# A change to a kernel

A Trainium2 kernel in raw Bass. Each change is traced through the code before it is run; then its result is given, and at the end why.

## The inputs

From the reference program:

~~~python
D_MODEL = 1024
BATCH = 1
SEQ = 256
DEPTH = 1
GRID_W = 64
CTX_LEN = 256
A_HEADS = 8
A_HEAD_DIM = 64
D_A = A_HEADS * A_HEAD_DIM
LORA_W = 64
LORA_A = 64
LORA_G = 128
B_HEADS = 8
B_HEAD_DIM = 64
D_B = B_HEADS * B_HEAD_DIM
WIN_H = 8
WIN_W = 16
N_EXPERTS = 16
N_GROUPS = 4
EXPERTS_PER_GROUP = N_EXPERTS // N_GROUPS
TOP_K = 2
D_EXPERT = 512
RMS_EPS = 1e-6
GN_EPS = 64e-5
IN_SPLITS = (D_A, D_A, D_A, 2 * LORA_W, 2 * LORA_A, LORA_G, D_B, D_B, D_B, D_MODEL, D_MODEL)
IN_COLS = sum(IN_SPLITS)
IN_OFFSETS = tuple(int(o) for o in np.cumsum(IN_SPLITS)[:-1])
DEPTH_2 = 2
HEAD_DIM = 64
Q_BLOCK = 128
MIX_W = 256
N_BRANCH = 4
SB_HEADS = 4
NSA_HEADS = 4
NSA_GATES = 3
CMP_LEN = 32
CMP_STRIDE = 16
SEL_LEN = 64
SEL_TOPK = 16
WINDOW = 512
RET_HEADS = 4
RET_CHUNK = 128
GLA_HEADS = 4
GLA_DK = 32
GLA_DV = 64
GLA_LOWRANK = 16
GLA_TAU = 16.0
GLA_CHUNK = 64
PEER_HEADS = 8
N_KEYS = 128
N_EXPERTS_2 = N_KEYS * N_KEYS
PEER_TOPK = 16
PEER_QDIM = 256
PEER_BLOCK = 128
LN_EPS = 1e-5
def setup_inputs(seed=0):
    out = dict(first_inputs(seed))
    for name, value in second_inputs(seed + 1).items():
        if name != "x":
            out[name + "_2"] = value
    return out
def setup_inputs(seed=0):
    import zlib
    import numpy as np
    out = dict(_drawn_inputs(seed))
    spreads = {}
    factors = {'rw_w_lora_b': 4.612,
     'rw_k_a': 3.291,
     'rw_ln_g': 3.457,
     'rw_ln_b': 5.805,
     'na_q_g': 6.798,
     'na_k_g': 8.0,
     'na_rpb': 3.301,
     'nsa_cmp_pos_2': 5.32,
     'ret_gn_g_2': 26.851,
     'ret_gn_b_2': 25.591,
     'gla_w_alpha_2': 4.84,
     'gla_b_alpha_2': 8.0,
     'gla_norm_g_2': 24.931,
     'nsa_cmp_wk_2': 3.187}
    for name, (base, spread) in spreads.items():
        noise = np.random.default_rng([zlib.crc32(name.encode()), seed]).standard_normal(out[name].shape)
        drawn = base * np.exp(spread * noise) if base else spread * noise
        out[name] = jnp.asarray(drawn.astype(out[name].dtype))
    for name, factor in factors.items():
        out[name] = (out[name] * factor).astype(out[name].dtype)
    return out
~~~

## The kernel

This version passes the check below. Parts that the changes do not touch are left out, as marked.

~~~python
from contextlib import ExitStack
import numpy as np
import concourse.bass as bass
from concourse import mybir
F32 = mybir.dt.float32
F32R = mybir.dt.float32r
U32 = mybir.dt.uint32
I32 = mybir.dt.int32
ALU = mybir.AluOpType
ACT = mybir.ActivationFunctionType
AX = mybir.AxisListType.X
P = 128
# ... lines 13 to 23 left out
PAIRS = NH // 2
CH = 64
# ... lines 26 to 52 left out
        self.bank = [ctx.enter_context(nc.psum_tensor(f"bank{i}", [P, 512], F32)) for i in range(8)]
# ... lines 54 to 111 left out
    S = Stage(nc, name)
# ... lines 113 to 125 left out
    before = [max((i for i in range(j) if home[i] == home[j]), default=None) for j in range(len(jobs))]
# ... lines 127 to 354 left out
        S.link(dve, dve.scalar_tensor_tensor(out=gain[:, ks, :], in0=mod[:, KT + 2 * j:KT + 2 * j + 2, :], scalar=1.0,
                                             in1=C.v["norm1_g"][:, ks].unsqueeze(2).broadcast_to([P, 2, 2]),
                                             op0=ALU.add, op1=ALU.mult), "first_gain")
# ... lines 358 to 367 left out
    bank = C.bank
# ... lines 369 to 466 left out
    half = lambda i: slice(CH * i, CH * i + CH)
# ... lines 468 to 546 left out
def delta(C, Z, W, B):
    nc = C.nc
    STEPS = 4
    stages = [Stage(nc, f"delta{n}") for n in range(STEPS)]
    UN = 2 * NH
    SQ = 5
    CC = 2
    bank = C.bank
# ... lines 555 to 558 left out
    def lat(n, d):
        return slice(P * tile(n, d) - CTX, P * tile(n, d) - CTX + P)
    def half(i):
        return slice(CH * i, CH * i + CH)
    def cols(h):
        return slice(HD * h, HD * h + HD)
    def units(a, d):
        return a[:, d * NH:(d + 1) * NH]
    F = W["first"]
    qr, btok, ktok = F["qr"], B["btok"], B["ktok"]
    bb, kn = [F["bb"]] + 3 * [B["bb"]], [F["kn"]] + 3 * [B["kn"]]
    ein, eneg, tmp = F["ein"], F["eneg"], B["tmp"]
    X, MP, RQ, NT, FT, HB, ZT, SH = B["X"], B["MP"], B["RQ"], B["NT"], B["FT"], B["HB"], B["ZT"], B["SH"]
    V, yT = Z["v"], W["y"]
    groups = [(d, p) for d in range(2) for p in range(PAIRS)]
    NG = len(groups)
    quads = ((0, 0), (1, 1), (0, 1), (1, 0))
    def unit(d, p, i, c):
        return d * NH + 2 * p + (i ^ c)
    xbank = lambda d, q, j: bank[(2, 3, 0, 1)[2 * q + j]]
    mbank = lambda d, j: bank[6 - 2 * d + j]
    rbank = lambda s, b: bank[((0, 1, 2, 3, 4, 5, 0, 1), (4, 5, 0, 1, 2, 3, 4, 5), (4, 5, 0, 1, 2, 3, 4, 5))[s][b] if s < 3
                              else b]
    batch = lambda b: slice(2 * groups[b - b % 2][1] + groups[b][0] * NH + b % 2,
                            2 * groups[b - b % 2][1] + groups[b][0] * NH + b % 2 + 3, 2)
    def lies(i, s, c):
        return c ^ (i & (s - 1) & 1) if s else c
    tbank = lambda t: bank[(0, 1, 6, 7, 2, 3)[t]]
    gbank = lambda d: bank[2 + d]
    lbank = lambda d: bank[6 + d]
    turns = [(0, "b"), (0, "k"), (0, "q"), (1, "q"), (1, "b"), (1, "k")]
    token_turn = lambda d: turns.index((d, "b")) + 1
    now = lambda n, i: (2 * n + i) % 3
    chunk = lambda i, d: i if d == 0 else 1 - i
    with nc.Block() as block:
        @block.tensor
        def _(pe):
            def taken(n, s, b):
                if s < SQ:
                    pe.wait_ge(stages[n]["power"], s * NG + b + 1)
                pe.wait_ge(stages[n]["summed"], s * NG + b + 1)
            def project(n):
                S = stages[n]
                for d in range(2):
                    r = half(d)
                    pe.wait_ge(stages[n - 1]["masked"], 2)
                    product(pe, bank[6 + d][:, :], [(Z["lw"][r, tok(n, d)], W["wb"][r, :]),
                                                    (C.sq["ones"][r, :], W["w0"][r, :])]).then_inc(S["wl"], 1)
            def rates(n):
                S = stages[n]
                for d in range(2):
                    r = half(d)
                    taken(n - 1, 0, 3)
                    for p in range(PAIRS):
                        ins = product(pe, gbank(d)[:, p * P:(p + 1) * P],
                                      [(W["ab"][r, p * P:(p + 1) * P], Z["la"][r, tok(n, d)])])
                    ins.then_inc(S["al"], 1)
            def logs(n):
                S = stages[n]
                for d, side in enumerate(SIDES):
                    pe.wait_ge(S["sig"], d + 1)
                    pe.wait_ge(stages[n - 1]["w_out"], d + 1)
                    pe.wait_ge(stages[n - 1]["tok_q"], d + 1)
                    for p in range(PAIRS):
                        ins = pe.matmul(lbank(d)[:, p * P:(p + 1) * P], W["sig"][:, d, p * P:(p + 1) * P],
                                        C.sq[side + "_in"], start=True, stop=True)
                    ins.then_inc(S["logs"], 1)
            for step in range(STEPS):
                S = stages[step]
                latent = step >= 2
                last = step + 1 == STEPS
                for d in range(2):
                    if step:
                        pe.wait_ge(S["operands"], d + 1)
                    elif d:
                        pe.wait_ge(S["first"], 4)
                    if step and d:
                        if latent and step > 2:
                            pe.wait_ge(stages[step - 1]["y"], 2)
                        else:
                            pe.wait_ge(stages[step - 1]["hb"], 8)
                    for q in range(2):
                        if d:
                            pe.wait_ge(S["x"], 2 * q + 2)
# ... lines 643 to 649 stand in the diff
                                    at = (p % 2) * 256 + n * 128
                                    out = xbank(d, q, i ^ c)[half(c), at:at + 128]
                                    query = qr[half(i), d, p, :].rearrange("p (a c t) -> p a c t", a=2, c=CC)[:, :, c, :]
                                    if latent:
                                        pe.matmul(out.rearrange("p (a t) -> p a t", a=2), src[half(i), d, p, half(c)],
                                                  query, start=True, stop=True)
                                    else:
                                        pe.matmul(out[:, 0:CH], src[half(i), d, p, half(c)], query[:, 0, :],
                                                  start=True, stop=True)
                            for i, c in quads:
                                ins = pe.matmul(mbank(d, i ^ c)[half(c), p * CH:(p + 1) * CH], qr[half(i), d, p, half(c)],
                                                bb[step][half(i), d, p, half(c)], start=True, stop=True)
                        ins.then_inc(S["pairs"], 1)
                if not last:
                    project(step + 1)
                def products():
                    for d in range(2):
                        if not last:
                            pe.wait_ge(stages[step + 1]["sig"], d + 1)
                        for p in range(PAIRS):
                            for i, c in quads:
                                u = unit(d, p, i, c)
                                ins = pe.matmul(bank[6 + d][half(c), cols(u % NH)], X[half(c), u, 2, :],
                                                V[half(c), tile(step, d), cols(2 * p + i)], start=True, stop=True)
                        ins.then_inc(S["w"], 1)
                def turn_tokens():
                    for n, (d, what) in enumerate(turns):
                        pe.wait_ge(S["tails"], 2 * d + 2)
                        if n >= 4:
                            taken(step, 1, 5)
                        elif n >= 2:
                            pe.wait_ge(S["w_out"], n - 1)
                        else:
                            taken(step, 1, 3)
                        for p in range(PAIRS):
                            src = {"b": tmp[:, d, p, :], "k": eneg[:, d, p, :], "q": qr[:, d, p, 0:P]}[what]
                            ins = pe.transpose(tbank(n)[:, p * P:(p + 1) * P], src, C.sq["ident"])
                        ins.then_inc(S["turned"], 1)
                def emptied(s, b):
                    if s == 0:
                        if b == 7:
                            taken(step, 0, 1)
                    elif b == 7 and s < 3:
                        taken(step, s, 1)
                    elif s == 1:
                        if b < 5:
                            taken(step, 0, b + 4)
                        elif not last:
                            pe.wait_ge(stages[step + 1]["a"], 2)
                    elif s == 2:
                        if b == 1:
                            taken(step, 1, 7)
                        else:
                            pe.wait_ge(S["tok"], b - 1)
                    elif s == 3:
                        if b < 7:
                            taken(step, 2, b + 2)
                        else:
                            pe.wait_ge(S["w_out"], 2)
                            pe.wait_ge(S["tok_q"], 2)
                            if not last:
                                pe.wait_ge(stages[step + 1]["decays"], 4)
                def square_round(s, k):
                    powers = ([(1, 0, 0)] if s < SQ else []) + ([(0, 1, 1)] if s < SQ - 1 else []) + \
                             ([(2, 3, 2)] if s else [])
                    for q in range(2):
                        for left, right, at in powers:
                            for i in range(2):
                                u = groups[2 * k + q][0] * NH + 2 * groups[2 * k + q][1] + i
                                out = rbank(s, 2 * k + i)[:, q * 192 + at * CH:q * 192 + (at + 1) * CH]
                                for c in range(CC):
                                    h, to = half(lies(i, s, c)), half(lies(i, min(s + 1, SQ), c))
                                    part = lambda n: X[h, u, 0, :] if s == 0 and n == 1 else MP[h, u, n, :]
                                    ins = pe.matmul(out[to], part(left), part(right), start=True, stop=True)
                    ins.then_inc(S["round"], 1)
                for s in range(SQ + 1):
                    for k in range(NG // 2):
                        if s == 0:
                            pe.wait_ge(S["start"], groups[2 * k][0] + 1)
                            pe.wait_ge(S["x"], 8)
# ... lines 730 to 741 left out
                for b in range(4):
# ... lines 743 to 748 left out
                    for u in range(4 * b, 4 * b + 4):
                        for c in range(CC):
# ... lines 751 to 755 left out
                for d in range(2):
                    for p in range(PAIRS):
                        for i, c in quads:
# ... lines 759 to 762 left out
                for d in range(2):
                    for p in range(PAIRS):
                        for i, c in quads:
# ... lines 766 to 769 left out
                for d in range(2):
                    for p in range(PAIRS):
                        for i, c in quads:
# ... lines 773 to 793 left out
                if latent:
                    for d in range(2):
                        for p in range(PAIRS):
                            for i, c in quads:
# ... lines 798 to 802 left out
                if latent:
                    for d in range(2):
                        for p in range(PAIRS):
                            for i, c in quads:
# ... lines 807 to 812 left out
                    ins.then_inc(S["y_own"], 1)
                    pe.wait_ge(S["zt"], 4)
                    pe.wait_ge(S["hb"], 8)
                    for d in range(2):
                        pe.wait_ge(S["state"], d + 1)
                        for p in range(PAIRS):
                            for c in range(CC):
# ... lines 820 to 834 left out
        def _(pool):
# ... lines 836 to 838 left out
            for step in range(STEPS):
# ... lines 840 to 845 left out
                for d in range(2):
                    for c in range(CC):
# ... lines 848 to 858 left out
                        pool.wait_ge(S["turned"], token_turn(d))
                        for p in range(PAIRS):
                            pool.tensor_scalar(tmp[:, d, p, :], W["a"][:, d, p, :], C.v["k_a"][:, p:p + 1],
                                               C.v["one_minus_k_a"][:, p:p + 1], ALU.mult, ALU.add)\
                                .then_inc(after["rate"], 1)
                        pool.wait_ge(after["rate"], PAIRS * (d + 1))
                        pool.tensor_tensor(B["kn"][:, d, :, :], tmp[:, d, :, :], Z["k"][:, :, tok(step + 1, d)], ALU.mult)\
                            .then_inc(after["keys"], 1)
                if step < 2:
                    continue
                pool.wait_ge(S["operands"], 2)
                if step > 2:
                    pool.wait_ge(stages[step - 1]["y_state"], 2)
                pool.tensor_copy(ZT[:, :, :, :], qr[:, :, :, P:2 * P]).then_inc(S["queries"], 1)
        @block.scalar
        def _(act):
            def sigmoids(n):
                S = stages[n]
                for d in range(2):
                    act.wait_ge(S["wl"], d + 1)
                    act.activation(W["sig"][:, d, :], bank[6 + d][:, :], ACT.Sigmoid).then_inc(S["sig"], 1)
            def gains(n):
                S = stages[n]
                for d in range(2):
                    act.wait_ge(S["al"], d + 1)
                    if n > 1:
                        act.wait_ge(stages[n - 1]["operands"], d + 1)
                    for p in range(PAIRS):
                        ins = act.activation(W["a"][:, d, p, :], gbank(d)[:, p * P:(p + 1) * P], ACT.Sigmoid,
                                             bias=C.v["a0"][:, 4 * d + p:4 * d + p + 1])
                    ins.then_inc(S["a"], 1)
            def decays(n):
                S = stages[n]
                for d in range(2):
                    act.wait_ge(S["logs"], d + 1)
                    act.wait_ge(stages[n - 1]["whole"], 4)
                    for dst, scale in ((ein, 1.0), (eneg, -1.0)):
                        act.activation(dst[:, d, :, :].rearrange("p a c -> p (a c)"), lbank(d)[:, :], ACT.Exp,
                                       scale=scale).then_inc(S["decays"], 1)
            for step in range(STEPS):
                S = stages[step]
                latent = step >= 2
                last = step + 1 == STEPS
                if not last:
                    sigmoids(step + 1)
                for s in range(SQ):
                    to, of = (slice(0, 2), slice(0, 2)) if s < SQ - 1 else (slice(3, 4), slice(2, 3))
                    for b in range(NG):
                        act.wait_ge(S["round"], s * (NG // 2) + b // 2 + 1)
                        if b % 2:
                            act.wait_ge(S["summed"], s * NG + b)
                        act.activation(MP[:, batch(b), to, :], rbank(s, b)[:, 0:384]
                                       .rearrange("p (u a t) -> p u a t", u=2, a=3)[:, :, of, :], ACT.Copy)\
                           .then_inc(S["power"], 1)
                    if s == 2 and not last:
                        decays(step + 1)
                    if s == 0 and not last:
                        gains(step + 1)
                        if step:
                            act.wait_ge(stages[0]["table"], step)
                        act.activation(B["table"], C.eps[3], ACT.Exp).then_inc(stages[0]["table"], 1)
                    if s == 1:
                        for n, (d, what) in enumerate(turns):
                            if what != "q":
                                act.wait_ge(S["turned"], n + 1)
                                act.activation((btok if what == "b" else ktok)[:, d, :], tbank(n)[:, :], ACT.Copy)\
                                   .then_inc(S["tok"], 1)
                for b in range(1, NG, 2):
                    act.wait_ge(S["round"], SQ * (NG // 2) + b // 2 + 1)
                    act.activation(MP[:, batch(b), 3, :], rbank(SQ, b)[:, 0:384]
                                   .rearrange("p (u a t) -> p u a t", u=2, a=3)[:, :, 2, :], ACT.Copy).then_inc(S["power"], 1)
                for b in range(4):
                    act.wait_ge(S["solved"], b + 1)
                    act.activation(NT[:, 4 * b:4 * b + 4, :], bank[b][:, :].rearrange("p (u t) -> p u t", u=4), ACT.Copy,
                                   scale=-1.0).then_inc(S["nt"], 1)
                act.wait_ge(S["added"], 1)
                for i in range(2):
                    for d in range(2):
                        c, of = chunk(i, d), slice(d * 256, (d + 1) * 256)
                        for h in range(2):
# ... lines 939 to 949 stand in the diff
            def operands(n, d):
                S = stages[n]
                parts = lambda a: a.rearrange("p a (c t) -> p a c t", c=CC)
                query, key, grown = parts(qr[:, d, :, 0:P]), parts(W["kk"][:, :, tok(n, d)]), parts(ein[:, d, :, :])
                edge, inner, outer = ((slice(0, 1), slice(1, CH), slice(0, CH - 1)) if d == 0 else
                                      (slice(CH - 1, CH), slice(0, CH - 1), slice(1, CH)))
                dve.wait_ge(S["decays"], 2 * d + 2)
                dve.wait_ge(stages[n - 1]["turned"], 6)
                dve.tensor_copy(query[:, :, :, edge], key[:, :, :, edge]).then_inc(S["made"], 1)
                dve.tensor_tensor(query[:, :, :, inner], key[:, :, :, inner], grown[:, :, :, outer], ALU.mult)\
                   .then_inc(S["made"], 1)
                if n >= 2:
                    if n > 2:
                        dve.wait_ge(stages[n - 1]["queries"], 1)
                    dve.tensor_tensor(qr[:, d, :, P:2 * P], Z["r"][:, :, lat(n, d)], ein[:, d, :, :], ALU.mult)\
                       .then_inc(S["made"], 1)
                dve.wait_ge(S["keys"], d + 3)
                dve.tensor_tensor(kn[n][:, d, :, :], kn[n][:, d, :, :], eneg[:, d, :, :], ALU.mult)\
                   .then_inc(S["made"], 1)
                dve.wait_ge(S["made"], (4 if n >= 2 else 3) * (d + 1))
                S.link(dve, dve.tensor_tensor(bb[n][:, d, :, :], bb[n][:, d, :, :], eneg[:, d, :, :], ALU.mult), "operands")
            first_operands(stages[0], dve, F, W["kk"], 1)
            for step in range(STEPS):
                S = stages[step]
                latent = step >= 2
                last = step + 1 == STEPS
                def whole(d):
                    return ein[:, d, :, CH - 1 if d == 0 else 0:P:CH]
                def tails(d):
                    decay = whole(d).unsqueeze(3).broadcast_to([P, PAIRS, CC, CH])
                    parts = lambda a: a[:, d, :, :].rearrange("p a (c t) -> p a c t", c=CC)
                    dve.tensor_tensor(parts(tmp), parts(bb[step]), decay, ALU.mult).then_inc(S["tails"], 1)
                    dve.tensor_tensor(parts(eneg), parts(kn[step]), decay, ALU.mult).then_inc(S["tails"], 1)
                w = 2 if latent else 1
                for d in range(2):
                    for q in range(2):
                        dve.wait_ge(S["pairs"], 2 * d + q + 1)
                        for j in range(2):
                            u = d * NH + 4 * q + j
                            dve.tensor_tensor(X[:, u:u + 3:2, :, :].rearrange("p u (n a) t -> p u n a t", n=2)[:, :, :, 0:w, :],
                                              xbank(d, q, j)[:, :].rearrange("p (u n a t) -> p u n a t", u=2, n=2, a=2)
                                              [:, :, :, 0:w, :],
                                              C.masks[:, 2 * d:2 * d + w, :].unsqueeze(1).unsqueeze(1)
                                              .broadcast_to([P, 2, 2, w, CH]), ALU.mult).then_inc(S["x"], 1)
                    for j in range(2):
                        dve.tensor_tensor(units(MP, d)[:, j::2, 0, :],
                                          mbank(d, j)[:, 0:256].rearrange("p (a t) -> p a t", a=PAIRS),
                                          C.masks[:, 2 * (1 - d), :].unsqueeze(1).broadcast_to([P, PAIRS, CH]), ALU.mult)\
                           .then_inc(S["masked"], 1)
                    dve.wait_ge(S["x"], 4 * d + 4)
                    dve.wait_ge(S["masked"], 2 * d + 2)
                    dve.tensor_tensor(units(MP, d)[:, :, 3, :], C.masks[:, 4, :].unsqueeze(1).broadcast_to([P, NH, CH]),
                                      units(X, d)[:, :, 0, :], ALU.subtract).then_inc(S["start"], 1)
                def advance_sums(s, b):
                    dve.wait_ge(S["round"], s * (NG // 2) + b // 2 + 1)
                    if s < SQ and b % 2 == 0:
                        dve.wait_ge(S["power"], s * NG + b + 1)
                    of = rbank(s, b)[:, 0:384].rearrange("p (u a t) -> p u a t", u=2, a=3)
                    if s == SQ:
                        ins = dve.tensor_copy(MP[:, batch(b), 3, :], of[:, :, 2, :])
                    elif s in (0, SQ - 1):
                        ins = dve.tensor_tensor(MP[:, batch(b), 2, :], of[:, :, 0, :],
                                                C.masks[:, 4, :].unsqueeze(1).broadcast_to([P, 2, CH]), ALU.add)
                    else:
                        ins = dve.tensor_tensor(MP[:, batch(b), 2:4, :], of[:, :, 0:3:2, :],
                                                C.masks[:, 4:6, :].unsqueeze(1).broadcast_to([P, 2, 2, CH]), ALU.add)
                    ins.then_inc(S["summed"], 1)
                def query_out(d, pieces):
                    n = turns.index((d, "q"))
                    dve.wait_ge(S["turned"], n + 1)
                    for j in pieces:
                        to = units(RQ, d)[:, :, 0:CH].rearrange("p (a j) t -> p a j t", j=2)[:, :, j, :]
                        of = tbank(n)[:, :].rearrange("p (a i c) -> p a i c", a=PAIRS, i=2)
                        dve.tensor_copy(to[half(0)], of[half(0), :, j, :])
                        ins = dve.tensor_copy(to[half(1)], of[half(1), :, 1 - j, :])
                    if j == 1:
                        ins.then_inc(S["tok_q"], 1)
                for b in range(NG):
                    advance_sums(0, b ^ 1)
                for d in range(2):
                    tails(d)
                if not step:
                    dve.wait_ge(S["tails"], 4)
                for d in range(2):
                    dve.wait_ge(S["w"], d + 1)
                    dve.tensor_copy(units(RQ, d)[:, :, CH:2 * CH], bank[6 + d][:, :].rearrange("p (h t) -> p h t", h=NH))\
                       .then_inc(S["w_out"], 1)
                dve.wait_ge(S["start"], 2)
                for s in range(1, SQ):
                    for b in range(NG):
                        advance_sums(s, b ^ 1)
                        if s == 2 and b in (1, 3):
                            query_out(1, [b // 2])
                    if s == 1:
                        query_out(0, [0, 1])
                for b in range(0, NG, 2):
                    advance_sums(SQ, b)
                if not last:
                    for d in range(2):
                        operands(step + 1, d)
                dve.wait_ge(S["factor"], 1)
                dve.wait_ge(S["whole"], 4)
                for i in range(2):
                    for d in range(2):
                        c = chunk(i, d)
                        for h in range(2):
                            f = FT[half(h), c, d, :, :].rearrange("p a t -> p (a t)")
                            dve.tensor_tensor(f, f, bank[6 + (h ^ c)][half(h), d * 256:(d + 1) * 256], ALU.add)\
                               .then_inc(S["ft"], 1)
                def state(i):
                    for d in range(2):
                        c = chunk(i, d)
                        dve.wait_ge(S["hb"], 4 * i + 4)
                        dve.wait_ge(S["advanced"], 2 * i + d + 1)
                        dve.tensor_tensor(SH[:, now(step, i + 1), d, :, :].rearrange("p a t -> p (a t)"), bank[d][:, 0:256],
                                          HB[:, c, d * 256:(d + 1) * 256], ALU.add).then_inc(S["state"], 1)
                state(0)
                if latent:
                    dve.wait_ge(S["z"], 1)
                    dve.wait_ge(S["queries"], 1)
                    for i, c in quads:
                        dve.tensor_tensor(ZT[half(i), :, :, half(c)], ZT[half(i), :, :, half(c)],
                                          bank[2 + (i ^ c)][half(i), :].rearrange("p (d a t) -> p d a t", d=2, a=PAIRS),
                                          ALU.add).then_inc(S["zt"], 1)
# ... lines 1074 to 1080 stand in the diff
                                          bank[4 + d][:, :].rearrange("p (a t) -> p a t", a=PAIRS), ALU.add)\
                           .then_inc(S["y"], 1)
                    dve.wait_ge(S["y"], 2)
        @block.gpsimd
        def _(pool):
            pool.wait_ge(stages[3]["pairs"], 1)
            pool.wait_ge(stages[3]["power"], 1)
            pool.wait_ge(stages[3]["masked"], 1)
            stages[0].close(C)
            stages[1].close(C)
            C.sweep()
    stages[2].close(C)
    stages[3].close(C)
def close(C, A, Z, y, ya, yb, gates, xT, mod, g2, h2, rw, router):
    nc = C.nc
    S = Stage(nc, "close")
    bank = C.bank
    PAIR = KT // 2
    two = lambda a, n: a[:, n:n + 2, :].rearrange("p a t -> p (a t)")
    gate = lambda i, b: two(gates, i * KT + 2 * b)
    work = gates[:, KT:2 * KT, :]
    rk, vT, sq = Z["q"], Z["kb"][:, 0:2, :], Z["kb"][:, 2:4, :]
    vT2 = vT.rearrange("p a (b c) -> p (a b) c", b=2)
    with ExitStack() as local:
        sb = lambda name, shape, dt=F32: local.enter_context(nc.sbuf_tensor(name, shape, dt))
        pick, back, root = sb("y_pick", [P, 12, ROWS1]), sb("y_back", [NH, PAIRS, P]), sb("y_root", [NH, SEQ])
        mh = sb("close_halves", [P, 2, KT, SEQ], F32R)
        apart = sb("close_apart", [P, 80])
        w2 = sb("close_weights", [P, 4, 2, TILE // 2], F32R)
        rstd, acc = sb("close_rstd", [P, SEQ]), sb("close_squares", [P, SEQ])
        proj = lambda i, m: C.ring[:, 2 * (1 - i) + m // 4, :].rearrange("p (k c) -> p k c", k=PAIRS)\
            [:, :, P * (m % 4):P * (m % 4) + P]
        out_tile = lambda n: C.ring[:, (4 + n) % RING, :]
        with nc.Block() as block:
            @block.sync
            def _(sp):
                for n in range(4):
                    sp.dma_start(C.ring[:, n, :], A["proj_ab"][(n + 2) % 4]).then_inc(S[f"proj{n}"], 16)
                    if not n:
                        for dst, src in ((pick[:, :, :], A["head_pick"]), (back[:, :, :], A["head_back"][0:NH, 0:PAIRS, :])):
                            sp.dma_start(dst, src).then_inc(S["small"], 16)
                for n in range(4):
                    if n >= 2:
                        sp.wait_ge(S["pair"], 2 * (n - 1))
                    sp.dma_start(out_tile(n), A["w_out"][n]).then_inc(S[f"out{n}"], 16)
                for dst, src in router:
                    sp.dma_start(dst, src).then_inc(S["router"], 16)
                sp.wait_ge(S["router"], 16 * len(router))
            @block.tensor
            def _(pe):
                for n in range(2):
                    pe.wait_ge(S["ya"], n + 1)
                    pe.matmul(bank[6 + n][:, :], C.sq["head_ones"], two(ya, 2 * n), start=True, stop=True)\
                      .then_inc(S["sum"], 1)
                pe.wait_ge(S["rk"], PAIRS)
                for n in range(2):
                    ins = pe.matmul(bank[4 + n][:, :], C.sq["head_ones"], two(rk, 2 * n), start=True, stop=True)
                ins.then_inc(S["rk_sum"], 1)
                def pair(i, b):
                    if b % 2 == 0:
                        pe.wait_ge(S[f"proj{2 * (1 - i) + b // 2}"], 16)
                    src = yb if i else ya
                    for m in (2 * b, 2 * b + 1):
                        w = proj(i, m)
                        ins = product(pe, bank[b % 2 if i else b][:, (m % 2) * SEQ:(m % 2) * SEQ + SEQ],
                                      [(w[:, k, :], src[:, k, :]) for k in range(PAIRS)])
                    ins.then_inc(S["pair"], 1)
                pe.wait_ge(S["v"], 2)
                pair(1, 0)
                pe.wait_ge(S["small"], 32)
                pe.wait_ge(S["squares"], 2)
                for p in range(PAIRS):
                    ins = pe.matmul(bank[6][0:NH, 0:SEQ], pick[:, p, 0:NH], sq[:, p // 2, (p % 2) * SEQ:(p % 2) * SEQ + SEQ],
                                    start=(p == 0), stop=(p == PAIRS - 1))
                ins.then_inc(S["square_sum"], 1)
                pair(1, 1)
                pe.wait_ge(S["inverse"], 1)
                for p in range(PAIRS):
                    ins = pe.matmul(bank[6 + p // 2][:, (p % 2) * SEQ:(p % 2) * SEQ + SEQ], back[:, p, :], root[:, :],
                                    start=True, stop=True)
# ... lines 1161 to 1322 left out
    S = Stage(nc, "na")
# ... lines 1324 to 1449 left out
    S = Stage(nc, "moe")
# ... lines 1451 to 1485 left out
        at = sb("r_at", [P, TT])
# ... lines 1487 to 1912 left out
def first_block(C, A, xT, consts):
    nc = C.nc
    with ExitStack() as outer:
# ... lines 1916 to 1927 left out
        with ExitStack() as mid:
# ... lines 1929 to 2067 left out
            with ExitStack() as local:
                sl = lambda name, shape: local.enter_context(nc.sbuf_tensor(name, shape, F32))
                W = {"kk": kk, "a": sl("w_a", [P, 2, PAIRS, P]), "sig": sl("w_sig", [P, 2, NH * HD]),
# ... lines 2071 to 2115 left out
    S = Stage(nc, f"mix{l_}")
# ... lines 2117 to 2133 left out
    bank = C.bank
# ... lines 2135 to 2138 left out
    half = lambda i: slice(CH * i, CH * i + CH)
# ... lines 2140 to 2823 left out
    S = Stage(nc, f"peer{l_}")
    NB = 4
    PAIR = KT // 2
    bank = C.bank
# ... lines 2828 to 2891 left out
        use = [place[:j + 1].count(place[j]) for j in range(ROWS)]
# ... lines 2893 to 3521 left out
def layer(C, A, l_, xT, E, out):
    nc = C.nc
    with ExitStack() as outer:
# ... lines 3525 to 3527 left out
        V = {name: v2[:, at:at + n] for name, (at, n) in VEC2_AT.items()}
# ... lines 3529 to 3555 left out
        for name, (at, n) in VEC_AT.items():
# ... lines 3557 to 3614 left out
    for name, (at, n) in VEC_AT.items():
# ... lines 3616 to 3700 left out
        for name, (at, n) in VEC2_AT.items():
# ... lines 3702 to 3717 left out
~~~

## The check

Each version is built for the chip and then run in the instruction-level simulator with its race detector on. The run must end, and the outputs must be finite and agree with the reference within bounds. A version can fail by a data race, a semaphore race, a deadlock, NaN or inf, wrong values, a read of memory that it has not written, or a refusal by the build. The simulator fills memory that was never written with NaN and refuses most reads of bytes that still belong to an earlier tile. The race detector takes semaphore waits and drains, with what follows from them, as order. Queue order serves between TensorE's matmuls and transposes, except in the row-tile case below; on another engine it does not order a compute instruction's write after an earlier compute instruction's read, whatever the distance. It also counts as data races, when nothing orders them, two engines on one PSUM bank and 32-partition quadrant, reads included; two matmuls from different row tiles of one tiling mode into one bank and quadrant; and two Pool instructions in which different Q7 cores both read or both write the same 16 partitions, the cores being counted from each operand's start partition. A wait on an engine's compute instruction covers its earlier compute instructions. Most reads of SBUF or PSUM bytes last written under another tensor's name are refused, padding included.

## Change 1, to the kernel above

~~~diff
--- before.py
+++ after.py
@@ -643,7 +643,8 @@
                         elif step and q:
                             pe.wait_ge(stages[step - 1]["state"], 4)
                         elif step > 2:
-                            pe.wait_ge(stages[step - 1]["y_own_out"], 8)
+                            pe.wait_ge(stages[step - 1]["y_own_out"], 4)
+                            pe.wait_ge(stages[step - 1]["y_own_lower"], 4)
                         for p in range(2 * q, 2 * q + 2):
                             for n, src in enumerate((bb[step], kn[step])):
                                 for i, c in quads:
@@ -939,11 +940,11 @@
                             act.activation(HB[half(h), c, of], bank[4 + (h ^ c)][half(h), of], ACT.Copy).then_inc(S["hb"], 1)
                 if latent:
                     act.wait_ge(S["y_own"], 1)
-                    for i, c in quads:
+                    for c in range(CC):
                         for d in range(2):
                             at = lat(step, d).start + CH * c
-                            act.activation(yT[half(i), d, :, at:at + CH],
-                                           bank[6 + (i ^ c)][half(i), d * 256:(d + 1) * 256]
+                            act.activation(yT[half(0), d, :, at:at + CH],
+                                           bank[6 + c][half(0), d * 256:(d + 1) * 256]
                                            .rearrange("p (a t) -> p a t", a=PAIRS), ACT.Copy).then_inc(S["y_own_out"], 1)
         @block.vector
         def _(dve):
@@ -1074,7 +1075,15 @@
                 state(1)
                 dve.wait_ge(S["state"], 4)
                 if latent:
-                    dve.wait_ge(S["y_own_out"], 8)
+                    dve.wait_ge(S["y_own"], 1)
+                    for c in range(CC):
+                        for d in range(2):
+                            at = lat(step, d).start + CH * c
+                            dve.tensor_copy(yT[half(1), d, :, at:at + CH],
+                                            bank[6 + (1 ^ c)][half(1), d * 256:(d + 1) * 256]
+                                            .rearrange("p (a t) -> p a t", a=PAIRS)).then_inc(S["y_own_lower"], 1)
+                    dve.wait_ge(S["y_own_out"], 4)
+                    dve.wait_ge(S["y_own_lower"], 4)
                     for d in range(2):
                         dve.wait_ge(S["y_state"], d + 1)
                         dve.tensor_tensor(yT[:, d, :, lat(step, d)], yT[:, d, :, lat(step, d)],
~~~

### Trace

1. The hunks in order.
 - PE, start of a step (branch `elif step > 2`): one wait on `stages[step - 1]["y_own_out"]` at 8 becomes two, `y_own_out` at 4 and `y_own_lower` at 4.
 - ACT, latent steps: the loop over `quads` (4 pairs, 2 values of `d`, 8 copies) becomes `c` by `d`, 4 copies, partitions `half(0)` only, from `bank[6 + c]` into `yT`.
 - DVE, after `state(1)`: the wait on `y_own_out` at 8 goes. In come a wait on `y_own` at 1, four `tensor_copy` of `half(1)` from `bank[6 + (1 ^ c)]` into `yT` that increment `y_own_lower`, then waits for `y_own_out` 4 and `y_own_lower` 4 before the adds from `bank[4 + d]`.

2. Coverage. Do the two loops together reproduce the eight old copies? The old loop ran `quads = ((0, 0), (1, 1), (0, 1), (1, 0))` as (i, c), with source `bank[6 + (i ^ c)][half(i)]`.
 - i=0, c=0: bank 6, partitions 0-63. ACT with c=0 reads `bank[6 + 0][half(0)]`.
 - i=0, c=1: bank 7, partitions 0-63. ACT with c=1 reads `bank[7][half(0)]`.
 - i=1, c=1: bank 6, partitions 64-127. DVE with c=1 reads `bank[6 + (1 ^ 1)]`, bank 6.
 - i=1, c=0: bank 7, partitions 64-127. DVE with c=0 reads bank 7.
 For each, d=0 takes columns 0-255 and d=1 columns 256-511. The destination columns start at `lat(step, d).start + CH * c` on both engines, exactly as before. All eight blocks appear once, each from its old source.

3. Counts. ACT increments `y_own_out` 2 × 2 = 4 times per latent step; DVE increments `y_own_lower` 4 times. `S = stages[step]`, so step 2 and step 3 use separate semaphores and no count carries over. Each wait asks for the full 4, so no subset of increments meets it early. A leftover 8 on `y_own_out` would hang; both printed waits are changed. PE lines 773-834 are partly left out, so whether another wait stands there is not visible.

4. DVE operands. The output is `yT[half(1), d, :, at:at + CH]`, 64 × 4 × 64; the input is 256 columns rearranged with `a=PAIRS`, PAIRS being 4, also 64 × 4 × 64. The start partition on both sides is 64. The PSUM page of the Trainium skill allows VectorE to read PSUM and limits an instruction to one PSUM tensor input; this copy has one. The destination is SBUF, where DVE already wrote the same tensor in the `y` add. The operands are legal.

5. PSUM conflict between ACT and DVE. Can both read banks 6 and 7 at the same moment? ACT may still be copying c=1 from bank 7 while DVE copies c=0 from bank 7. ACT touches partitions 0-63 (quadrants 0 and 1), DVE 64-127 (quadrants 2 and 3). The Trainium skill's PSUM page states that a collision is per bank and quadrant, and that different quadrants of one bank ran clean. No quadrant is shared.

6. PSUM conflict between PE and DVE inside the step. DVE waits `S["y_own"]` at 1, and PE attaches it to the last matmul of the y_own group by `ins.then_inc(S["y_own"], 1)`. The check states that a wait on an engine's compute instruction covers its earlier compute instructions, so every write to banks 6 and 7 of that group precedes the copies. After `y_own` PE waits `zt` 4, `hb` 8 and `state`, then produces `y_state`, which DVE reads from `bank[4 + d]`. The deciding lines 820-834 are left out, but the add's source places that result in banks 4 and 5.

7. PE and the next step. At step 3, d=0, `mbank(0, j)` is `bank[6 + j]`, so PE overwrites banks 6 and 7. With d=0, q=0, `elif step and q` fails and `elif step > 2` applies: PE waits for `y_own_out` 4 and `y_own_lower` 4 of stage 2. Those cover ACT's four reads and DVE's four reads. With q=1 the wait on `state` is taken, later in the same PE stream. Could `project(3)` or `logs(3)` reach banks 6 and 7 before the copies of step 2? `project(step + 1)` is issued early in step 2, before y_own. Its results are consumed by ACT's `sigmoids`, and the decays read from `lbank` feed `operands(step + 1, d)`, which DVE runs ahead of `state(0)`. No printed write to these banks follows y_own before step 3.

8. Writes and reads of `yT`. ACT writes partitions 0-63, DVE 64-127, so the concurrent copies are disjoint in SBUF. The add reads and writes all 128 partitions. Is the same-engine dependency ordered? The VectorE page warns that the drain does not make a same-engine read after write safe; here `dve.wait_ge(S["y_own_lower"], 4)` stands before the add, and `y_own_out` 4 covers ACT's half. Step 2 and step 3 handle different slices through `lat(step, d)`, and DVE ends each latent step with `dve.wait_ge(S["y"], 2)`. The definition of `tile`, on which `lat` rests, is left out; the per-step wait orders DVE's own accesses regardless.

9. Earlier users of the `yT` bytes. Did the upper half rely on an order that only ACT had? The old ACT copies had `y_own` as their immediate wait, and DVE now has the same wait plus `state` 4, `hb` 8 and its own earlier work. The buffer is `W["y"]`; its allocation is left out, so any aliasing is not visible, and the printed lines show no other user.

10. Deadlock. DVE reaches `y_own` after `state` 4. Does PE's `y_own` need anything that DVE issues later? What DVE supplies to PE around there is `ft`, `state` and `zt`: all of it precedes the new wait in DVE's stream. After it, DVE waits on `y_own_out`, which ACT delivers after `hb` and `y_own`, and neither engine waits on `y_own_lower` in step 2 apart from DVE itself. At step 3 PE waits for `y_own_lower` of stage 2, which DVE increments without anything that PE issues at step 3. There is no cycle.

11. Semaphore life. `y_own_lower` belongs to stages 2 and 3 only. `stages[0].close(C)` and `stages[1].close(C)` in the Pool block do not touch it, while `stages[2].close(C)` and `stages[3].close(C)` come after the block. Two semaphores are added; the chip has 256 per core. The number alive here cannot be formed, since `Stage` is left out.

12. Loop names. The new `c`, `d` and `at` are rebound before each use; `state`, `tails` and `operands` set or take their own. The following `for d in range(2)` rebinds `d`.

13. Forecast. The riskiest new access is DVE's read of banks 6 and 7 against PE's mask products of step 3; `pe.wait_ge(stages[step - 1]["y_own_lower"], 4)` closes it. The concurrent ACT read is closed by the disjoint quadrants. What remains is unseen: another wait on the old count, or the semaphore budget. The version should pass.

Verdict before the run: it passes the check (chance of passing: 88 in 100).

### Result

The version passed the check.

## Why change 1 passed

A near version failed with a data race:

~~~text
PsumBankConflict: PSUM bank conflict (core 0): Activation READ(bank6) and the earlier DVE READ(bank6) both use PSUM bank 6, partitions 0-31, and nothing orders them: the earlier instruction is DVE instruction #562 and engine Activation is only synchronized with DVE instructions through #555.
Prior Instruction I-7930 : DVE TensorCopy wait:S[delta2_y_own]>=1 out=[dt.float32@z_vb_set+1152:[[2048, 64], [256, 4], [1, 64]]] in=[dt.float32@bank6_set+256:[[512, 64], [1, 256]]]  update:S[delta2_y_own_second]++1
[cut]
~~~

From that version to this one (the hunks that bear on the fault; one other is left out):

~~~diff
--- before.py
+++ after.py
@@ -941,9 +941,10 @@
                 if latent:
                     act.wait_ge(S["y_own"], 1)
-                    for i, c in quads:
-                        at = lat(step, 0).start + CH * c
-                        act.activation(yT[half(i), 0, :, at:at + CH],
-                                       bank[6 + (i ^ c)][half(i), 0:256]
-                                       .rearrange("p (a t) -> p a t", a=PAIRS), ACT.Copy).then_inc(S["y_own_out"], 1)
+                    for c in range(CC):
+                        for d in range(2):
+                            at = lat(step, d).start + CH * c
+                            act.activation(yT[half(0), d, :, at:at + CH],
+                                           bank[6 + c][half(0), d * 256:(d + 1) * 256]
+                                           .rearrange("p (a t) -> p a t", a=PAIRS), ACT.Copy).then_inc(S["y_own_out"], 1)
         @block.vector
         def _(dve):
@@ -1076,11 +1077,12 @@
                 if latent:
                     dve.wait_ge(S["y_own"], 1)
-                    for i, c in quads:
-                        at = lat(step, 1).start + CH * c
-                        dve.tensor_copy(yT[half(i), 1, :, at:at + CH],
-                                        bank[6 + (i ^ c)][half(i), 256:512]
-                                        .rearrange("p (a t) -> p a t", a=PAIRS)).then_inc(S["y_own_second"], 1)
+                    for c in range(CC):
+                        for d in range(2):
+                            at = lat(step, d).start + CH * c
+                            dve.tensor_copy(yT[half(1), d, :, at:at + CH],
+                                            bank[6 + (1 ^ c)][half(1), d * 256:(d + 1) * 256]
+                                            .rearrange("p (a t) -> p a t", a=PAIRS)).then_inc(S["y_own_lower"], 1)
                     dve.wait_ge(S["y_own_out"], 4)
-                    dve.wait_ge(S["y_own_second"], 4)
+                    dve.wait_ge(S["y_own_lower"], 4)
                     for d in range(2):
                         dve.wait_ge(S["y_state"], d + 1)
~~~

After `S["y_own"]` reaches 1, ACT and DVE may both read banks 6 and 7 at once. No wait orders one engine's copies against the other's until `dve.wait_ge(S["y_own_out"], 4)`. That is the place where the change could most easily have broken.

What keeps it right is the split by partition. ACT reads `bank[6 + c][half(0), d * 256:(d + 1) * 256]`, partitions 0-63, and DVE reads `bank[6 + (1 ^ c)][half(1), d * 256:(d + 1) * 256]`, partitions 64-127. No 32-partition quadrant is shared, whatever the timing.

The near version split by column: ACT read `bank[6 + (i ^ c)][half(i), 0:256]`, DVE read `256:512` of the same bank and half. The columns were disjoint but the quadrants were the same. Its message names an ACT read and a DVE read of bank 6, partitions 0-31, and the DVE input is `bank6_set+256`, 64 partitions by 256 columns, which is the copy for i=0, c=0.

The deciding rule is in the check, and the Trainium skill's PSUM page agrees: two engines in one bank and quadrant collide, reads and disjoint columns included, while different quadrants of one bank ran clean. PE's later `mbank` writes to banks 6 and 7 are held by the waits on `y_own_out` and `y_own_lower`.

On a chip. No chip run of this version is shown, and a pass in the simulator leaves that open.

The trace in hindsight. The forecast was right. Step 5 decided it: ACT on quadrants 0 and 1, DVE on 2 and 3, of the same bank. The near version's message shows the same pair of reads colliding when the quadrants coincide. 

Steps 3, 6, 7, 9 and 11 leaned on left-out lines: another wait on `y_own_out`, the bank of the `y_state` product, where `logs` is issued, the allocation behind `W["y"]`, and the semaphore budget. The pass settles that none of these fails in the simulator. The near message also shows that `yT` lies in a buffer named `z_vb_set`, which step 9 could not see.

To carry over. When copies out of a PSUM bank are shared between ScalarE and VectorE with no wait between them, check that the split is by 32-partition quadrant or by bank; a split by columns leaves both engines in the same quadrant, and even two reads collide.
